# A change to a kernel

A Trainium2 kernel in raw Bass. Each change is traced through the code before it is run; then its result is given, and at the end why.

## The inputs

From the reference program:

~~~python
D_MODEL = 1024
BATCH = 1
SEQ = 1024
DEPTH = 1
MIX_WIDTH = D_MODEL
PLE_DIM = 256
DA_WIDTH = MIX_WIDTH // 2
DA_HEADS = 4
DA_V_DIM = DA_WIDTH // DA_HEADS
DA_HEAD_DIM = DA_V_DIM // 2
ROT_DIM = DA_HEAD_DIM // 4
ROPE_THETA = 500000.0
Q_BLOCK = 128
HG_WIDTH = MIX_WIDTH - DA_WIDTH
HG_HEADS = 4
HG_KEY_DIM = HG_WIDTH // HG_HEADS
HG_VAL_DIM = HG_WIDTH // HG_HEADS
CHUNK = 64
D_FF = 2816
CONV_WIDTH = 3
EPS = 1e-6
IN_SPLIT_SIZES = (
    DA_HEADS * 2 * DA_HEAD_DIM,
    DA_HEADS * 2 * DA_HEAD_DIM,
    DA_HEADS * DA_V_DIM,
    HG_HEADS * HG_KEY_DIM,
    HG_HEADS * HG_KEY_DIM,
    HG_HEADS * HG_KEY_DIM,
    HG_HEADS * HG_VAL_DIM,
    HG_HEADS * HG_VAL_DIM,
)
IN_COLS = sum(IN_SPLIT_SIZES)
IN_SPLIT_POINTS = tuple(int(c) for c in np.cumsum(IN_SPLIT_SIZES)[:-1])
HEAD_DIM = 64
CONV_HEADS = 4
ATTN_HEADS = 8
SGU_HEADS = 4
CONV_W = CONV_HEADS * HEAD_DIM
ATTN_W = ATTN_HEADS * HEAD_DIM
SGU_W = SGU_HEADS * HEAD_DIM
D_MIX = CONV_W + ATTN_W + SGU_W
def setup_inputs(seed=0):
    out = dict(first_inputs(seed))
    for name, value in second_inputs(seed + 1).items():
        if name != "x":
            out[name + "_2"] = value
    return out
def setup_inputs(seed=0):
    import zlib
    import numpy as np
    out = dict(_drawn_inputs(seed))
    spreads = {}
    factors = {'lam_q1': 64.0,
     'hg_lb_gamma': 3.104,
     'ffn_conv_b': 5.149,
     'norm_ple_g': 6.537,
     'q_norm_g_2': 5.144,
     'k_norm_g_2': 7.132,
     'sgu_norm_g_2': 6.376,
     'sgu_b_2': 4.696,
     'norm3_g_2': 36.358}
    for name, (base, spread) in spreads.items():
        noise = np.random.default_rng([zlib.crc32(name.encode()), seed]).standard_normal(out[name].shape)
        drawn = base * np.exp(spread * noise) if base else spread * noise
        out[name] = jnp.asarray(drawn.astype(out[name].dtype))
    for name, factor in factors.items():
        out[name] = (out[name] * factor).astype(out[name].dtype)
    return out
~~~

## The kernel

This version passes the check below. Parts that the changes do not touch are left out, as marked.

~~~python
import itertools
from contextlib import ExitStack
import numpy as np
import concourse.bass as bass
from concourse import mybir
F32 = mybir.dt.float32
F32R = mybir.dt.float32r
I32 = mybir.dt.int32
ALU = mybir.AluOpType
ACT = mybir.ActivationFunctionType
AX_X = mybir.AxisListType.X
P = 128
T = 1024
HALF = 512
KT = 8
FT = 22
# ... lines 17 to 74 left out
E_A22, E_S1, E_S3, E_A11, E_S2, E_A12, E_S4 = range(7)
# ... lines 76 to 80 left out
KFIN = (4, 5, 6, 7, 0, 1, 2, 3)
# ... lines 82 to 84 left out
KPAIR = KT // 2
SQ_POOL = (0, 6)
T_USED = (3, 6, 8, 10)
class Plan:
    def __init__(self, turn, n_pairs, depths, prior, order, late_order, switch):
        self.turn, self.n_pairs = turn, n_pairs
# ... lines 91 to 97 left out
        self.block0 = prior.block0 + 7 * len(prior.groups) if prior else 0
# ... lines 99 to 108 left out
        self.before = [max([m for m in range(n) if self.slot[m] == self.slot[n]], default=None)
                       for n in range(self.entries)]
# ... lines 111 to 125 left out
        self.full_end = n
# ... lines 127 to 148 left out
        for ms in self.groups:
            for jj, m in enumerate(ms):
# ... lines 151 to 168 left out
    def added(self, g, at_, c):
        return self.add0 + 28 * g + 4 * at_ + c + 1
    def bank(self, g, at_, c):
        return 4 * ((g + at_ + 1) % 2) + c
# ... lines 173 to 182 stand in the diff
TURN = (6.28125, float(_c2), float(np.float32(TWO_PI - 6.28125 - _c2)))
def half_no(u, hf):
    return 2 * u + hf + 1
SEGS = [seg for j in range(KT) for seg in
        ([(j, HALF * (j // 4), P * (j % 4 + 1), True)] + ([(j, 0, HALF, False)] if j >= 4 else []))]
NSEG = len(SEGS)
def filling(u0, n, slots, nk=KT, first=0, end=None):
    steps = [(u, hf, k) for u in range(u0, u0 + n) for hf in range(2) for k in range(nk)][first:end]
# ... lines 191 to 230 left out
def bass_two_blocks(nc, io):
    ctx = ExitStack()
    with ctx:
# ... lines 234 to 245 left out
        w_raw = at("w_raw", (2, T), 160 * KB)
        w_hi = at("w_hi", (2, T), 168 * KB, F32R)
# ... lines 248 to 349 left out
        class Operands:
            def __init__(self, name, places, squares, ring_at, stage_at, raw_at, sum_at):
                self.comb = [[at(f"{name}_comb{n}{j}", (4, HALF), pl[n] * KB, F32R) for n in range(2)]
                             for j, pl in enumerate(places)]
                self.stage = [at(f"{name}_stage{j}", (4, HALF), pl[1] * KB) for j, pl in enumerate(places)]
                self.lower = [[at(f"{name}_lower{n}{j}", T, pl[2 + n] * KB, F32R) for n in range(2)]
                              for j, pl in enumerate(places)]
                self.first = [[at(f"{name}_first{n}{j}", HALF, pl[4 + n] * KB, F32R) for n in range(2)]
                              for j, pl in enumerate(places)]
                self.square = [at(f"{name}_square{t}", T, squares[t] * KB) for t in range(2)]
                self.ring = [[at(f"{name}_ring{n}{r}", (3, HALF), o[n] * KB, F32R) for n in range(2)]
                             for r, o in enumerate(ring_at)]
                self.wait_ = [at(f"{name}_wait{r}", (3, HALF), o * KB) for r, o in enumerate(stage_at)]
                self.raw = [quarter] + [[at(f"{name}_raw{jj}{i}", HALF, o * KB)[:, :] for i, o in enumerate(os)]
                                        for jj, os in enumerate(raw_at)]
                self.sums = [asum, chunk] + [at(f"{name}_sum{jj}", HALF, o * KB) for jj, o in enumerate(sum_at)]
            def block(self, name, j, low):
                if name == "B11":
                    return self.first[j][low][:, :]
                if name in ("B21", "B22"):
                    c = HALF * (name == "B22")
                    return self.lower[j][low][:, c:c + HALF]
                return self.comb[j][low][:, COMB[name], :]
        quarter = [w_raw[:, i // 2, i % 2 * HALF:(i % 2 + 1) * HALF] for i in range(4)]
# ... lines 374 to 380 stand in the diff
                       ((88, 90, 92, 94),), ())
        hbuf = at("hbuf", (2, T), -15 * KB)
        hcomb = at("hcomb", (4, HALF), 112 * KB)
        late_sq = [of1.square, of2.square]
# ... lines 385 to 395 left out
        hidden = [nc.dram_tensor(f"hidden{ff.turn}", (ff.n_mids, P, 7, HALF), F32, kind="Internal").ap()
                  for ff in (FF1, FF2)]
# ... lines 398 to 401 left out
        w_in = [sem(f"w_in{s}") for s in range(2)]
        w_hi_done = sem("w_hi_done")
# ... lines 404 to 409 left out
        h_hi = sem("h_hi")
        h_lo = sem("h_lo")
# ... lines 412 to 495 left out
        f_full = sem("f_full")
        f_read = sem("f_read")
        p1_out = sem("p1_out")
        x_add = sem("x_add")
# ... lines 500 to 514 left out
        x_fin = sem("x_fin")
# ... lines 516 to 534 left out
        e_out = sem("e_out")
        block = ctx.enter_context(nc.Block())
        @block.sync
        def _(sp_):
            sp_.dma_start(vec[:, :], io["vec"]).then_inc(vec_in, 16)
            for k in range(KT):
                sp_.dma_start(x[:, k, :], io["x"][:, k, :]).then_inc(x_in[k], 16)
                if k < 2:
                    sp_.dma_start(w_raw[:, k, :], io["w_mix"][k]).then_inc(w_in[k], 16)
# ... lines 544 to 548 left out
            def load_mix(u):
                sp_.wait_ge(w_split, u - 1)
                sp_.dma_start(w_raw[:, u % 2, :], io["w_mix"][u]).then_inc(w_in[u % 2], 16)
# ... lines 552 to 602 left out
            def weights(name, u0, n, cols=(T, T), first=0, skip=0):
                src = io[name]
                def load(i, s, u):
                    sp_.wait_ge(w_split, u - 1)
                    sp_.dma_start(w_raw[:, s, 0:cols[s]],
                                  src[bass.ds(2 * i + s + skip, 1), :, 0:cols[s]].rearrange("u p n -> (u p) n")
                                  ).then_inc(w_in[s], 16)
# ... lines 610 to 612 left out
            def load_quarter(ff, name, q, i):
# ... lines 614 to 619 left out
                elif i == 1:
                    sp_.wait_ge(s_ready, ff.sum_no["pair", q - 1, E_S4])
                    if q == 1:
                        sp_.wait_ge(e_lo, ff.entry(0, E_A12) + 1)
# ... lines 624 to 634 left out
            for k in range(2 * KT):
                u = U_OUT + k
                sp_.wait_ge(w_split, u - 1)
                sp_.dma_start(w_raw[:, u % 2, 0:HALF], io["w_out"][k]).then_inc(w_in[u % 2], 16)
# ... lines 639 to 647 left out
            def load_down(ff, of, name, m, i):
# ... lines 649 to 668 left out
                else:
                    sp_.wait_ge(f_full, ff.done(q, E_S4 if jj > 1 else E_S1))
# ... lines 671 to 679 left out
            def load_block(ff, of, n):
# ... lines 681 to 685 left out
                if n >= 2:
                    sp_.wait_ge(block_lo, ff.block0 + n - 1)
                elif n:
                    sp_.wait_ge(f_full, ff.done(ff.n_pairs - 1, E_S4))
# ... lines 690 to 692 left out
            def load_emb(ff, name, v, h):
# ... lines 694 to 700 left out
                elif h:
                    sp_.wait_ge(e_lo, ff.entry(ff.n_pairs - 1, E_A22) + 1)
                    sp_.wait_ge(s_ready, ff.sum_no["pair", ff.n_pairs - 1, E_S1])
                else:
                    sp_.wait_ge(e_lo, ff.entry(ff.n_pairs - 1, E_S3) + 1)
                sp_.dma_start(quarter[2 + h], io[name][v, :, h * HALF:(h + 1) * HALF]
                              ).then_inc(quarter_in[2 + h], 16)
            def load_p(ff, name, k):
                sp_.wait_ge(f_full, ff.done(ff.n_pairs - 1, E_S1))
                sp_.dma_start(p_raw[k][:, :], io[name][:, k, :]).then_inc(p_in[k], 16)
            def feed_forward_weights(ff, of, first, second, p_name, emb_name, u0):
# ... lines 712 to 746 left out
                for u in range(u0, u0 + 2):
                    sp_.wait_ge(e_lo, (ff.emb_entry(1, 1) if u > u0 else ff.down_entry(ff.groups[-1][-1], E_S4)) + 1)
                    sp_.dma_start(w_raw[:, u % 2, :], io[emb_name][NE + u - u0]).then_inc(w_in[u % 2], 16)
# ... lines 750 to 761 left out
            for u in range(U_SB, U_OUT2):
# ... lines 763 to 766 left out
                sp_.dma_start(w_raw[:, u % 2, :], io["w_mix2"][u - U_SB]).then_inc(w_in[u % 2], 16)
# ... lines 768 to 772 left out
        def _(pool):
# ... lines 774 to 780 left out
            def split(u0, n, cols=(T, T)):
                def one_unit(u, s, turn, high_there, calm=None):
                    if not high_there:
                        if calm:
                            pool.wait_ge(w_ready, calm[0])
                        pool.wait_ge(w_in[s], 16 * (turn + 1))
                        pool.wait_ge(acc_full, half_no(u - 2, 1))
                        nc.gpsimd.tensor_tensor(w_hi[:, s, 0:cols[s]], w_raw[:, s, 0:cols[s]],
                                                zero.to_broadcast([P, cols[s]]), ALU.add).then_inc(w_hi_done, 1)
                    pool.wait_ge(w_hi_done, u + 1)
                    if calm:
                        pool.wait_ge(w_ready, calm[1])
                    nc.gpsimd.tensor_tensor(w_lo[:, s, 0:cols[s]], w_raw[:, s, 0:cols[s]],
                                            w_hi[:, s, 0:cols[s]].bitcast(F32), ALU.subtract).then_inc(w_split, 1)
# ... lines 795 to 806 left out
            def split_ahead(u):
                s = u % 2
                pool.wait_ge(w_in[s], 16 * (u // 2 + 1))
                pool.wait_ge(acc_full, half_no(u - 2, 1))
                nc.gpsimd.tensor_tensor(w_hi[:, s, :], w_raw[:, s, :], zero.to_broadcast([P, T]),
                                        ALU.add).then_inc(w_hi_done, 1)
                pool.wait_ge(w_hi_done, u + 1)
# ... lines 814 to 822 left out
            def lows_and_sums(ff, u0, cols, q):
                for u in range(u0, u0 + KT):
                    s = u % 2
                    pool.wait_ge(w_hi_done, u + 1)
                    nc.gpsimd.tensor_tensor(w_lo[:, s, 0:cols], w_raw[:, s, 0:cols],
                                            w_hi[:, s, 0:cols].bitcast(F32), ALU.subtract).then_inc(w_split, 1)
# ... lines 829 to 832 left out
            def low(ff, e, src):
                r = ff.place(e)
                pool.wait_ge(e_hi_done, e + 1)
                nc.gpsimd.tensor_tensor(ring(w_lo, r), src, ring(w_hi, r).bitcast(F32),
                                        ALU.subtract).then_inc(e_lo, 1)
            def feed_forward(ff, of, q1, u0):
                tt = nc.gpsimd.tensor_tensor
                def unit_low(u):
                    pool.wait_ge(w_hi_done, u + 1)
                    tt(w_lo[:, u % 2, :], w_raw[:, u % 2, :], w_hi[:, u % 2, :].bitcast(F32),
                       ALU.subtract).then_inc(w_split, 1)
# ... lines 844 to 849 left out
                for q in range(ff.n_pairs):
# ... lines 851 to 855 left out
                    elif ff.turn:
                        pool.wait_ge(e_lo, FF1.down_entry(FF1.groups[-1][0], E_S4) + 1)
# ... lines 858 to 886 left out
                def combine(m, i):
                    jj = ff.depth_of[m]
                    total, (q0, q1, q2, q3) = of.sums[jj][:, :], of.raw[jj]
                    if i == E_S1:
# ... lines 891 to 895 left out
                        elif jj == 0:
                            pool.wait_ge(e_lo, ff.entry(ff.n_pairs - 1, E_S4) + 1)
# ... lines 898 to 909 left out
                for ms in ff.groups:
                    for lows_of, sums_of in ((E_A22, E_S1), (E_A11, E_S3), (E_S1, E_S2), (E_A12, None),
                                             (E_S3, None), (E_S2, E_S4), (E_S4, None)):
                        for m in ms:
                            down_low(m, lows_of)
                        if sums_of is not None:
                            for m in ms:
                                combine(m, sums_of)
# ... lines 918 to 927 stand in the diff
            lows_and_sums(FF1, U_OUTH, HALF, Q_FFN)
            feed_forward(FF1, of1, Q_PLE, U_PLE)
            split(U_PLE + 2, U_SB - U_PLE)
            split_ahead(U_SB + 2)
# ... lines 932 to 934 left out
            lows_and_sums(FF2, U_OUT2, T, Q_2)
            feed_forward(FF2, of2, Q_3, U_PLE2)
            split(U_PLE2 + 2, KT - 2)
        @block.tensor
        def _(pe):
# ... lines 940 to 1000 left out
            def gemm_loop(u0, n, hi, lo, nk, wait_k=None, first=0):
                with pe.Fori(first, n // 2, 1) as i:
                    for s in range(2):
                        gemm(u0 + 2 * i + s, s, hi, lo, nk, wait_k if s == 0 else None)
# ... lines 1005 to 1049 left out
            def product_step(ff, of, q, i, j, bank, start, stop, done):
# ... lines 1051 to 1057 left out
                if done:
                    last.then_inc(f_full, 1)
# ... lines 1060 to 1074 left out
            def downward(ff, of, g, at_):
# ... lines 1076 to 1078 left out
                pe.wait_ge(block_lo, ff.block0 + n + 1)
                if n == 0:
                    pe.wait_ge(hid_ready, 22 + 2 * ff.n_pairs if ff.turn else ff.n_pairs)
                elif n == 1:
                    pe.wait_ge(e_out, 2 * KT * ff.turn + KT)
                    pe.wait_ge(f_read, 7 * (ff.pair0 + ff.n_pairs))
                for jj, m in enumerate(ms):
# ... lines 1086 to 1089 left out
                    for c in range(4):
                        if jj == 0 and n >= 2:
                            pe.wait_ge(x_add, ff.added(g, at_, c) - 8)
# ... lines 1093 to 1100 left out
                        if ends or c == 3:
                            last.then_inc(f_full, 1)
            def embed(ff, v):
                n = ff.pair0 + ff.n_pairs - 1
                for h in range(2):
                    r = ff.place(ff.emb_entry(v, h))
                    pe.wait_ge(e_lo, ff.emb_entry(v, h) + 1)
                    for t in range(2):
                        for hf in range(2):
                            e = KT * v + 4 * h + 2 * t + hf
                            if e - KT * v >= 3:
                                pe.wait_ge(e_out, 2 * KT * ff.turn + e - 2)
                            elif v:
                                pe.wait_ge(x_add, ff.added(len(ff.groups) - 1, 5, 3))
# ... lines 1115 to 1130 left out
            def feed_forward(ff, of, u_last, n_stat, ss_count):
# ... lines 1132 to 1143 left out
                pe.wait_ge(t_lo, t0 + 3 * KPAIR)
# ... lines 1145 to 1159 left out
            for k in range(KT + 2):
                if k < KT:
                    pe.wait_ge(h_lo, k + 1)
# ... lines 1163 to 1263 left out
            for h in range(HEADS):
# ... lines 1265 to 1321 left out
                for c in range(KT):
# ... lines 1323 to 1328 left out
                    for n, (lhs, rhs) in enumerate(parts):
# ... lines 1330 to 1345 left out
                gated_half(U_OUTH, hf, HEADS - 1)
            for u in range(U_OUTH + 1, U_OUTH + KT):
                for hf in range(2):
                    for k in range(HEADS):
# ... lines 1350 to 1359 stand in the diff
                row_sums(ss)
                for hf in range(2):
                    for k in range(KT):
                        if hf == 0 and k == 6:
                            row_bcast(n, 5)
                        k_step(u0 + 1, hf, k, 1, a_hi, a_lo, KT, 2 + hf)
                if turn:
                    gemm_loop(u0, KT, a_hi, a_lo, KT, first=1)
                    return
                gemm_loop(u0, KT - 2, a_hi, a_lo, KT, first=1)
                gemm(u0 + KT - 2, 0, a_hi, a_lo, KT)
                steps = [(0, 0), (0, 1), (1, 0), (1, 1)] + [(hf, k) for k in range(2, KT) for hf in range(2)]
                for hf, k in steps:
                    last = k_step(u0 + KT - 1, hf, k, 1, a_hi, a_lo, KT)
# ... lines 1374 to 1376 left out
            def first_unit(k):
                pe.wait_ge(h_lo, H_1 + k + 1)
# ... lines 1379 to 1539 left out
        def _(dve):
# ... lines 1541 to 1552 left out
            def leave(u, dst, first=0, bank=0):
                for hf in range(2):
                    dve.wait_ge(acc_full, half_no(u, hf))
                    tt(dst[:, first + hf * HALF:first + (hf + 1) * HALF], ps[:, bank + hf, :],
                       rstd[:, hf * HALF:(hf + 1) * HALF], ALU.mult).then_inc(acc_free, 1)
# ... lines 1558 to 1564 left out
            def prep(q, k, gain, xk, h):
                dve.wait_ge(h_hi, h + k + 1)
                stt(a_lo[:, k, :], xk, gain, a_hi[:, k, :].bitcast(F32), ALU.mult,
                    ALU.subtract).then_inc(h_lo, 1)
# ... lines 1569 to 1637 left out
            for k in range(KT):
                dve.wait_ge(x_in[k], 16)
                dve.wait_ge(h_hi, k + 1)
                stt(a_lo[:, k, :], x[:, k, :], col("norm_mix", k), a_hi[:, k, :].bitcast(F32), ALU.mult,
                    ALU.subtract).then_inc(h_lo, 1)
# ... lines 1643 to 1689 left out
            def low(h, t, m):
                dve.wait_ge(qk_high, 4 * h + 2 * (1 - t) + m + 1)
                r, o = slice(64 * m, 64 * m + 64), slice(64 * (1 - m), 64 * (1 - m) + 64)
                hi = (dkk if t else dqs)[h % 2][m][r, :].bitcast(F32)
                ins = tt(dkl[h % 2][r, :] if t else dqs[h % 2][m][o, :], dq[h % 2][r, t, :], hi, ALU.subtract)
                if m:
                    ins.then_inc(qk_low, 1)
# ... lines 1697 to 1767 left out
            def weights_low(u):
                dve.wait_ge(w_hi_done, u + 1)
# ... lines 1770 to 1930 left out
            def lower_low(of, which, jj, gain):
                k4 = jj + KPAIR
                dve.wait_ge(t_hi, 3 * (KPAIR * which + jj) + 2)
# ... lines 1934 to 1943 left out
            def out_projection(u0, turn, of, gain):
# ... lines 1945 to 1950 left out
                for n in range(KT):
# ... lines 1952 to 1957 left out
                    dve.wait_ge(acc_free, half_no(u0 + n, 1))
# ... lines 1959 to 1971 left out
            def add_down(ff, g, at_):
                i = DORD[at_]
                for c in range(4):
                    n = ff.added(g, at_, c)
                    row, hf = {E_S1: (c + KPAIR, 1), E_A12: (c, 0), E_S4: (c, 1)}.get(i, (c + KPAIR, 0))
                    dst = x[:, row, hf * HALF:(hf + 1) * HALF]
                    dve.wait_ge(f_full, ff.bank_done(g, at_, c))
                    if n - 4 > ff.add0:
                        dve.wait_ge(x_add, n - 4)
                    ends = i == E_S4 and g + 1 == len(ff.groups)
                    if ends:
                        tt(dst, dst, ps[:, ff.bank(g, at_, c), :], ALU.subtract).then_inc(x_add, 1)
                    else:
                        tt(dst, ps[:, ff.bank(g, at_, c), :], dst, ALU.add).then_inc(x_add, 1)
            def block_low(ff, of, n):
                g = n // 7
                if g < len(ff.groups):
                    d = len(ff.groups[g])
                    hi, lo = of.ring[n % 3]
                    dve.wait_ge(block_hi, ff.block0 + n + 1)
                    tt(lo[:, 0:d, :], of.wait_[n % 2][:, 0:d, :], hi[:, 0:d, :].bitcast(F32),
# ... lines 1993 to 2000 stand in the diff
                def low(k):
                    dve.wait_ge(h_hi, h + KFIN.index(k) + 1)
                    stt(a_lo[:, k, :], x[:, k, :], col(gain, k), a_hi[:, k, :].bitcast(F32), ALU.mult,
                        ALU.subtract).then_inc(h_lo, 1)
                nc.vector.memset(ss[:, :], 0.0).then_inc(ss_zero, 1)
                for g in range(len(ff.groups)):
                    for at_ in range(7):
# ... lines 2008 to 2026 stand in the diff
                t4, t1, t3, t2 = (hcomb[:, n, :] for n in range(4))
                if m:
                    dve.wait_ge(hid_out, 48 * m)
# ... lines 2030 to 2033 left out
            def lower_row(ff, q, between, first, second):
# ... lines 2035 to 2037 left out
                dve.wait_ge(f_full, ff.done(q, E_S2))
# ... lines 2039 to 2062 left out
            def gated_tile(q):
# ... lines 2064 to 2067 left out
                if q == 0:
                    lower_row(FF1, q, right, left, right)
# ... lines 2070 to 2073 left out
                else:
                    lower_row(FF1, q, right, gate_row[:, 0:HALF], gate_row[:, HALF:T])
                    tt(gate, gate_row, rstd[:, :], ALU.mult).then_inc(gated, 1)
                dve.wait_ge(f_full, FF1.done(q, E_A12))
                tt(uv[:, 0, :], ps[:, bk[E_A12], :], rstd[:, 0:HALF], ALU.mult).then_inc(f_read, 1)
                dve.wait_ge(f_full, FF1.done(q, E_S4))
# ... lines 2080 to 2082 left out
                if q:
                    step(ins)
                else:
                    ins.then_inc(gated, 1)
# ... lines 2087 to 2092 stand in the diff
                tt(hbuf[:, q % 2, :], conv, uv_row, ALU.mult).then_inc(hid_ready, 1)
                dve.wait_ge(hid_ready, q + 1)
# ... lines 2095 to 2105 stand in the diff
            row_inverse(N_PLE, 1.0 / T)
            def final_low(k):
                dve.wait_ge(h_hi, H_1 + k + 1)
                stt(a_lo[:, k, :], x[:, k, :], dcol("fin_n1", k), a_hi[:, k, :].bitcast(F32), ALU.mult,
                    ALU.subtract).then_inc(h_lo, 1)
# ... lines 2111 to 2114 left out
            def embedding(u0, turn, rs):
# ... lines 2116 to 2119 left out
                dve.wait_ge(e_out, 2 * KT * (turn + 1))
                for k in range(KT):
# ... lines 2122 to 2124 left out
                    leave(u0 + k, pad_a[:, 0, :], 0, 2 if k == 1 else 0)
# ... lines 2126 to 2256 left out
            leave(U_SU, gu[:, 0, :])
# ... lines 2258 to 2268 left out
            out_projection(U_OUT2, 3, of2, "norm2")
            def squared_tiles(q):
                n = FF1.n_pairs + 2 * q
                f = 7 * (FF2.pair0 + q)
                bk = BANK if q else BANK_FIRST
                left, right = pad[:, 0:HALF], pad[:, HALF:T]
                if q == 0:
                    lower_row(FF2, q, right, left, right)
                    row_inverse(N_2, 1.0 / T)
# ... lines 2278 to 2283 stand in the diff
                dve.wait_ge(f_full, FF2.done(q, E_S4))
                tt(upper if q else uv[:, 1, :], ps[:, bk[E_S4], :], uv[:, 1, :], ALU.add).then_inc(f_read, 1)
                dve.wait_ge(f_read, f + 7)
                stt(uv[:, 1, :], upper if q else uv[:, 1, :], 0.0, rstd[:, HALF:T], ALU.max, ALU.mult).then_inc(hid_ready, 1)
                dve.wait_ge(hid_sq, 2 * q + 2)
# ... lines 2289 to 2297 stand in the diff
            downs(FF2, of2, H_3, "norm3")
            row_inverse(N_3, 1.0 / T)
            embedding(U_PLE2, 1, 6)
        @block.scalar
        def _(act):
            def av(out, in_, f, **kw):
                return nc.scalar.activation(out, in_, f, **kw)
# ... lines 2305 to 2316 left out
            def prep(q, k, gain, xk):
                av(a_hi[:, k, :], xk, ACT.Copy, scale=gain).then_inc(h_hi, 1)
# ... lines 2319 to 2327 left out
            def keep_rstd(n, bank=5):
                act.wait_ge(st_bc, bc_no(n))
                av(rstd[:, :], banks(bank), ACT.Copy).then_inc(rstd_ready, 1)
# ... lines 2331 to 2342 left out
            def first_high(k):
                act.wait_ge(x_in[k], 16)
                av(a_hi[:, k, :], x[:, k, :], ACT.Copy, scale=col("norm_mix", k)).then_inc(h_hi, 1)
# ... lines 2346 to 2352 left out
            for k in range(2):
                first_high(k)
                act.wait_ge(w_in[k], 16)
                av(w_hi[:, k, :], w_raw[:, k, :], ACT.Copy).then_inc(w_hi_done, 1)
# ... lines 2357 to 2375 left out
            def turned(h, qt, r):
# ... lines 2377 to 2380 left out
                av(dwt[:, r, :], ps[:, 6, :], ACT.Copy).then_inc(wt_ready, 1)
                if r == 0 and qt == 4:
                    output_half(h, 0)
            def output_half(h, hf):
                act.wait_ge(o_mm, KT * h + 4 * hf + 4)
                av(mix[:, h, hf * HALF:(hf + 1) * HALF], ps[:, 7, :], ACT.Copy).then_inc(o_out, 1)
            def high_q(h, m):
                act.wait_ge(qk_ready, 2 * h + 2)
                r = slice(64 * m, 64 * m + 64)
                av(dqs[h % 2][m][r, :], dq[h % 2][r, 0, :], ACT.Copy).then_inc(qk_high, 1)
            def high_k(h, m):
# ... lines 2392 to 2394 left out
                av(dkk[h % 2][m][r, :], dq[h % 2][r, 1, :], ACT.Copy).then_inc(qk_high, 1)
            def value_rows(h):
# ... lines 2397 to 2399 left out
                av(dvt[:, :, :], banks(4).rearrange("p (c e) -> p c e", c=KT), ACT.Copy).then_inc(v_ready, 1)
# ... lines 2401 to 2405 left out
            for m in range(2):
                r = slice(64 * m, 64 * m + 64)
                av(dqz[m][r, :], dq[0][r, 0, :], ACT.Copy).then_inc(z_in, 16)
# ... lines 2409 to 2433 left out
            def mix_high(k, hi):
                act.wait_ge(mix_ready, max(k + 1, HEADS))
                av(hi[:, :], mix[:, k, :], ACT.Copy).then_inc(f_hi, 1)
            def weights_high(u):
                act.wait_ge(w_in[u % 2], 16 * (u // 2 + 1))
                act.wait_ge(acc_full, half_no(u - 2, 1))
                av(w_hi[:, u % 2, :], w_raw[:, u % 2, :], ACT.Copy).then_inc(w_hi_done, 1)
            for h in range(HEADS):
# ... lines 2442 to 2452 left out
                av(hvt[:, :, :], banks(2).rearrange("p (c e) -> p c e", c=KT), ACT.Copy).then_inc(v_ready, 1)
                if h + 1 < HEADS:
                    weights_high(u + 5)
                for l in range(LEVELS):
                    for g in range(2):
# ... lines 2458 to 2462 left out
                        av(hkd_flat[:, g * HALF:(g + 1) * HALF].rearrange("p (n h t) -> p n h t", h=2, t=hs),
                           halves(hk, l, g * HALF, HALF), ACT.Copy).then_inc(k_joined, 1)
# ... lines 2465 to 2469 left out
                for d in range(2):
# ... lines 2471 to 2473 left out
                    av(hkd[:, :, :], banks(2).rearrange("p (c e) -> p c e", c=KT),
                       ACT.Copy).then_inc(kdt_ready, 1)
# ... lines 2476 to 2485 left out
                av(mix[:, HEADS + h, :], banks(6), ACT.Copy).then_inc(ho_out, 1)
# ... lines 2487 to 2489 left out
            def rounded(first, last, m):
                act.wait_ge(mix_ready, m)
                for k in range(first, last):
                    av(b_hi[:, k, :], mix[:, k, :], ACT.Copy).then_inc(f_hi, 1)
# ... lines 2494 to 2507 left out
            def highs(of, jj, gain):
                av(of.first[jj][0][:, :], x[:, jj, 0:HALF], ACT.Copy, scale=col(gain, jj)).then_inc(t_hi, 1)
                av(of.lower[jj][0][:, :], x[:, jj + KPAIR, :], ACT.Copy, scale=col(gain, jj + KPAIR)).then_inc(t_hi, 1)
            def output_weights_high(u, cols):
                act.wait_ge(w_split, u)
                act.wait_ge(w_in[u % 2], 16 * (u // 2 + 1))
                act.wait_ge(acc_full, half_no(u - 2, 1))
                av(w_hi[:, u % 2, 0:cols], w_raw[:, u % 2, 0:cols], ACT.Copy).then_inc(w_hi_done, 1)
            def combined_high(of, which, jj):
                act.wait_ge(t_stage, KPAIR * which + jj + 1)
                av(of.comb[jj][0][:, :, :], of.stage[jj][:, :, :], ACT.Copy).then_inc(t_hi, 1)
            def round_embedding(turn, k):
                act.wait_ge(p_in[k], 16 * (turn + 1))
                av(e_hi[:, k, :], p_raw[k][:, :], ACT.Copy).then_inc(p_hi, 1)
            def leave_embedding(turn, e):
                k, hf = e // 2, e % 2
                act.wait_ge(e_mm, 2 * KT * turn + e + 1)
                av(emb[k][:, hf * HALF:(hf + 1) * HALF], ps[:, (FF1, FF2)[turn].emb_bank(e), :], ACT.Copy).then_inc(e_out, 1)
            def entry_high(ff, of, e):
# ... lines 2527 to 2531 left out
                if before is not None:
# ... lines 2533 to 2535 left out
                    else:
                        act.wait_ge(f_full, ff.full[held])
# ... lines 2538 to 2550 left out
                av(ring(w_hi, ff.place(e)), src, ACT.Copy).then_inc(e_hi_done, 1)
            def copy_first(ff, q):
                act.wait_ge(f_full, ff.done(q, E_A11))
# ... lines 2554 to 2560 left out
                av(uv[:, 0, :], ps[:, bk[E_A11], :], ACT.Copy).then_inc(p1_out, 1)
# ... lines 2562 to 2567 left out
            def squares(q):
                for k, src in enumerate((pad[:, 0:T], uv_row)):
                    act.wait_ge(hid_ready, FF1.n_pairs + 2 * q + k + 1)
                    if k == 0:
                        act.wait_ge(hid_out, 48 * (FF2.mid0 + q))
                    av(hbuf[:, k, :], src, ACT.Square).then_inc(hid_sq, 1)
            def block_high(ff, of, n):
                g, at_ = divmod(n, 7)
# ... lines 2576 to 2588 stand in the diff
                last = ff.n_pairs - 1
                for q in range(ff.n_pairs):
                    for i in range(7):
                        if q == 1 and i == E_A22:
                            keep_rstd(n_stat, 2)
                        if q and i == (E_A22 if q > 1 else E_S3):
                            first_part(q - 1)
                        if q and i == (E_S1 if q > 1 else E_A11):
                            second_part(q - 1)
                        if i == (E_S2 if q else E_S1):
# ... lines 2599 to 2605 stand in the diff
                            for n in range(max(2 * i, SQ_POOL[ff.turn]) + 2, min(2 * i + 4, KT)):
# ... lines 2607 to 2612 stand in the diff
                second_part(last)
                leave_embedding(ff.turn, 2)
                leave_embedding(ff.turn, 3)
                block_high(ff, of, 1)
# ... lines 2617 to 2620 left out
                block_high(ff, of, 2)
                for g, ms in enumerate(ff.groups):
                    for at_, i in enumerate(DORD):
                        for m in ms:
                            entry_high(ff, of, ff.down_entry(m, i) + 4)
                        block_high(ff, of, 7 * g + at_ + 3)
            def ends(ff, q, gain, u0):
                def high(k):
                    if k < KPAIR:
                        act.wait_ge(x_add, ff.added(len(ff.groups) - 1, 6, k))
                    else:
                        act.wait_ge(x_fin, 2 * ff.turn + k // 2 - 1)
                    av(a_hi[:, k, :], x[:, k, :], ACT.Copy, scale=col(gain, k)).then_inc(h_hi, 1)
                def square(n):
                    if n > 1:
                        act.wait_ge(ss_ready, q + n - 1)
                    av(sq[:, n % 2, 0:T], x[:, KFIN[n], :], ACT.Square).then_inc(sq_ready, 1)
                def leave(n):
                    leave_embedding(ff.turn, KT + n)
# ... lines 2640 to 2670 stand in the diff
            entry_high(FF1, of1, 0)
            for n in range(KT):
                if n + 2 < KT:
                    output_weights_high(U_OUTH + n + 2, HALF)
                elif n == KT - 2:
                    entry_high(FF1, of1, 1)
                else:
                    act.wait_ge(acc_full, half_no(U_OUTH + n, 1))
                    entry_high(FF1, of1, 3)
                act.wait_ge(acc_free, half_no(U_OUTH + n, 1))
                if n % 2:
                    highs(of1, n // 2, "norm_ffn")
                elif n:
                    combined_high(of1, 0, n // 2 - 1)
                if n == KT - 2:
                    entry_high(FF1, of1, 2)
            combined_high(of1, 0, KPAIR - 1)
            for n in range(2):
                late_square(0, n)
            feed_forward(FF1, of1, N_FFN, first_tap, gelu)
            ends(FF1, Q_PLE, "norm_ple", U_PLE)
            def final_high(k):
                if k < KT - 1:
                    act.wait_ge(a_free, k + 1)
                av(a_hi[:, k, :], x[:, k, :], ACT.Copy, scale=dcol("fin_n1", k)).then_inc(h_hi, 1)
            def embedding(u0, turn, n):
                row_sqrt(n)
                keep_rstd(n)
                for k in range(KT):
                    for hf in range(2):
                        c = slice(hf * HALF, (hf + 1) * HALF)
                        act.wait_ge(acc_free, half_no(u0 + k, hf))
# ... lines 2703 to 2742 left out
            def turned_weights(p, n, hh):
# ... lines 2744 to 2748 left out
                av(swt[:, 2 * (s % 2) + hh, 0:w], ps[:, 6, 0:w], ACT.Copy).then_inc(swt_ready, 1)
            def out_rows(p, n):
                j, _, _, masked = SEGS[n]
                if j % 4 == 3 and (j < 4 or not masked):
                    act.wait_ge(so_mm, 2 * (NSEG * p + n) + 2)
                    c = slice(j // 4 * HALF, (j // 4 + 1) * HALF)
                    av(mix[:, 2 + p, c], ps[:, 7, :], ACT.Copy).then_inc(so_out, 1)
            def square(p, t):
                act.wait_ge(acc_free, half_no(U_SB + 3 * p + t, 1))
                act.wait_ge(st_sum, N_QK + p)
                av((c_buf, ss)[t][:, :], sk[p % 2][:, t, :], ACT.Square).then_inc(sq_qk, 1)
            for p in range(HEADS):
                if p == 0:
# ... lines 2762 to 2764 left out
                    av(rstd_f[:, :], banks(2), ACT.Copy).then_inc(xf_ready, 1)
                    head_sqrt(N_QK)
                    act.wait_ge(x_out, 16 * KT)
                for n in range(NSEG + 2):
# ... lines 2769 to 2773 left out
                    if n == 0:
                        act.wait_ge(sv_tr, p + 1)
                        av(svt[:, :, :], banks(6).rearrange("p (c e) -> p c e", c=KT),
                           ACT.Copy).then_inc(sv_ready, 1)
# ... lines 2778 to 2802 left out
            for j in range(2):
                act.wait_ge(g_tr, j + 1)
                av(gvt[:, j, :, :], banks(6 - 4 * j).rearrange("p (c e) -> p c e", c=KT),
                   ACT.Copy).then_inc(gt_ready, 1)
            for j in range(2):
# ... lines 2808 to 2813 left out
                else:
                    act.wait_ge(xf_ready, 1)
                    av(rstd[:, :], rstd_f[:, :], ACT.Copy).then_inc(xf_ready, 1)
# ... lines 2817 to 2937 left out
~~~

## The check

Each version is built for the chip and then run in the instruction-level simulator with its race detector on. The run must end, and the outputs must be finite and agree with the reference within bounds. A version can fail by a data race, a semaphore race, a deadlock, NaN or inf, wrong values, a read of memory that it has not written, or a refusal by the build. The simulator fills memory that was never written with NaN and refuses most reads of bytes that still belong to an earlier tile. The race detector takes semaphore waits and drains, with what follows from them, as order. Queue order serves between TensorE's matmuls and transposes, except in the row-tile case below; on another engine it does not order a compute instruction's write after an earlier compute instruction's read, whatever the distance. It also counts as data races, when nothing orders them, two engines on one PSUM bank and 32-partition quadrant, reads included; two matmuls from different row tiles of one tiling mode into one bank and quadrant; and two Pool instructions in which different Q7 cores both read or both write the same 16 partitions, the cores being counted from each operand's start partition. A wait on an engine's compute instruction covers its earlier compute instructions. Most reads of SBUF or PSUM bytes last written under another tensor's name are refused, padding included.

## Change 1, to the kernel above

~~~diff
--- before.py
+++ after.py
@@ -173,10 +173,10 @@
     def emb_bank(self, e):
         if e < KT:
             return e % 3
-        return (((2, 3, 0), (4, 5, 6))[self.turn])[(e - KT) % 3]
+        return ((4, 5, 6))[(e - KT) % 3]
     def emb_done(self, v, h):
         return 2 * KT * self.turn + KT * v + 4 * h + 4
-FF1 = Plan(0, FT, (2, 2, 2, 2, 3), None, (1, 3, 0, 2), (1, 3, 2, 0), 18)
+FF1 = Plan(0, FT, (3, 3, 3, 2), None, (1, 3, 0, 2), (1, 3, 2, 0), 18)
 FF2 = Plan(1, FT2 // 2, (2,) * 8, FF1, (0, 2, 1, 3), (0, 1, 2, 3), 13)
 MAGIC = 1.5 * 2.0**23
 _c2 = np.floor((TWO_PI - 6.28125) * 2.0**20) / 2.0**20
@@ -374,7 +374,7 @@
         chunk = at("chunk", HALF, TMP + 8256 + 2048)
         asum = at("asum", HALF, TMP + 8256)
         of1 = Operands("fa", ((0, 8, 32, 36, 40, 42), (120, 24, 64, 44, 84, 86), (48, 104, 16, 92, 20, 22),
-                              (56, 96, 76, 68, 72, 74)), (112, 116), ((24, 48), (0, 8), (56, 16)), (-7, 32),
+                              (56, 96, 76, 68, 72, 74)), (112, 116), ((0, 8), (56, 16), (24, 48)), (-7, 32),
                        ((80, 82, 88, 90), (40, 42, 44, 46)), (84,))
         of2 = Operands("fb", ((0, 8, 16, 20, 24, 26), (28, 36, 44, 48, 52, 54), (56, 96, 72, 76, 64, 66),
                               (104, 120, 80, 84, 68, 70)), (88, 92), ((28, 36), (0, 8), (56, 44)), (-7, 16),
@@ -918,10 +918,9 @@
                 for h in range(2):
                     low(ff, ff.emb_entry(1, h), quarter[2 + h])
                 for k in range(KT):
-                    if k == 6:
-                        unit_low(u0)
+                    if k in (1, 4):
+                        unit_low(u0 + k // 4)
                     sums_of_squares(q1, k)
-                unit_low(u0 + 1)
             split(U_DA, 6)
             pool.wait_ge(w_split, U_OUT)
             split(U_OUT, KT, (HALF, HALF))
@@ -1350,10 +1349,10 @@
                         gated_half(u, hf, k)
             feed_forward(FF1, of1, U_OUTH + KT - 1, N_FFN, Q_FFN + KT)
             def embedding(n, q0, h0, u0, turn):
-                for hf in range(2):
-                    for at_, k in enumerate(KFIN):
-                        if hf == 0:
-                            pe.wait_ge(h_lo, h0 + at_ + 1)
+                pe.wait_ge(e_out, 2 * KT * turn + KT + 6)
+                for at_, k in enumerate(KFIN):
+                    pe.wait_ge(h_lo, h0 + at_ + 1)
+                    for hf in range(2):
                         k_step(u0, hf, k, 0, a_hi, a_lo, KT, at_=at_)
                 pe.wait_ge(e_out, 2 * KT * (turn + 1))
                 pe.wait_ge(ss_ready, q0 + KT)
@@ -1993,8 +1992,7 @@
                        ALU.subtract).then_inc(block_lo, 1)
             x11, x12 = x[:, 0:KPAIR, 0:HALF], x[:, 0:KPAIR, HALF:T]
             x21, x22 = x[:, KPAIR:KT, 0:HALF], x[:, KPAIR:KT, HALF:T]
-            def differences(j):
-                r = slice(2 * j, 2 * j + 2)
+            def differences(r):
                 step(tt(x12[:, r, :], x22[:, r, :], x12[:, r, :], ALU.subtract))
                 step(tt(x22[:, r, :], x21[:, r, :], x22[:, r, :], ALU.subtract))
             def downs(ff, of, h, gain):
@@ -2008,19 +2006,15 @@
                         if g + 1 == len(ff.groups) and at_ == 6:
                             for j in range(2):
                                 r = slice(2 * j, 2 * j + 2)
-                                dve.wait_ge(x_add, ff.added(g, 5, 3))
+                                dve.wait_ge(x_add, ff.added(g, 5, 2 * j + 1))
                                 tt(x22[:, r, :], x21[:, r, :], x22[:, r, :], ALU.subtract).then_inc(x_fin, 1)
                             dve.wait_ge(x_fin, 2 * ff.turn + 2)
                             for j in range(2):
                                 r = slice(2 * j, 2 * j + 2)
                                 step(tt(x12[:, r, :], x22[:, r, :], x12[:, r, :], ALU.subtract))
-                            low(4)
-                            low(5)
                         add_down(ff, g, at_)
                         block_low(ff, of, 7 * g + at_ + 3)
-                low(6)
-                low(7)
-                for k in range(KPAIR):
+                for k in KFIN:
                     low(k)
             def hidden_sums(m):
                 b11, b12, b21, b22 = (hbuf[:, n // 2, n % 2 * HALF:(n % 2 + 1) * HALF] for n in range(4))
@@ -2087,6 +2081,8 @@
                 dve.wait_ge(tap_first, q + 1)
                 step(stt(conv, gate, col("conv_w1", q), conv, ALU.mult, ALU.add))
                 stt(conv, pad[:, 2:T + 2], col("conv_w2", q), conv, ALU.mult, ALU.add).then_inc(conv_done, 1)
+                if q in (2, 4, 6, 8):
+                    differences(slice(q // 2 - 1, q // 2))
                 dve.wait_ge(act_done, q + 1)
                 if q > 1:
                     dve.wait_ge(hid_out, 48 * (q // 2))
@@ -2095,11 +2091,8 @@
                 if q % 2:
                     hidden_sums(q // 2)
             for q in range(FF1.n_pairs):
-                if q in (2, 3):
-                    differences(q - 2)
-                if q + 1 == FF1.n_pairs:
-                    block_low(FF1, of1, 0)
                 gated_tile(q)
+            block_low(FF1, of1, 0)
             block_low(FF1, of1, 1)
             block_low(FF1, of1, 2)
             downs(FF1, of1, H_PLE, "norm_ple")
@@ -2278,6 +2271,8 @@
                     dve.wait_ge(rstd_ready, 5)
                 else:
                     lower_row(FF2, q, right, gate_row[:, 0:HALF], gate_row[:, HALF:T])
+                    if q + 1 == FF2.n_pairs:
+                        block_low(FF2, of2, 0)
                 stt(pad[:, 0:T], gate_row if q else pad[:, 0:T], 0.0, rstd[:, :], ALU.max, ALU.mult).then_inc(hid_ready, 1)
                 dve.wait_ge(f_full, FF2.done(q, E_A12))
                 stt(uv[:, 0, :], ps[:, bk[E_A12], :], 0.0, rstd[:, 0:HALF], ALU.max, ALU.mult).then_inc(f_read, 1)
@@ -2289,9 +2284,7 @@
                 hidden_sums(FF2.mid0 + q)
             for q in range(FF2.n_pairs):
                 if q in (2, 3):
-                    differences(q - 2)
-                if q + 1 == FF2.n_pairs:
-                    block_low(FF2, of2, 0)
+                    differences(slice(2 * q - 4, 2 * q - 2))
                 squared_tiles(q)
             block_low(FF2, of2, 1)
             block_low(FF2, of2, 2)
@@ -2576,13 +2569,13 @@
                 if g >= len(ff.groups):
                     return
                 d = len(ff.groups[g])
-                if n == 0:
+                if n == 0 and ff.turn:
                     act.wait_ge(f_full, ff.done(ff.n_pairs - 1, E_S3))
                 elif n < 3:
                     act.wait_ge(f_full, ff.done(ff.n_pairs - 1, E_S4))
                 else:
                     act.wait_ge(f_full, ff.bank_done((n - 3) // 7, (n - 3) % 7, 3))
-                loads = (ff.block0 + n) // 2 if ff.turn == 0 else 18 - n % 2 + n // 2
+                loads = (ff.block0 + n) // 2
                 act.wait_ge(block_in[n % 2], 16 * (loads + 1))
                 av(of.ring[n % 3][0][:, 0:d, :], of.wait_[n % 2][:, 0:d, :], ACT.Copy).then_inc(block_hi, 1)
             def feed_forward(ff, of, n_stat, first_part, second_part):
@@ -2599,7 +2592,7 @@
                             copy_first(ff, q)
                         if q == last and i in (E_S2, E_A12):
                             round_embedding(ff.turn, i - E_S2)
-                        if q == last and i == E_A12:
+                        if ff.turn and q == last and i == E_A12:
                             block_high(ff, of, 0)
                         entry_high(ff, of, ff.entry(q, i) + 4)
                         if q == 0 and i <= E_S3:
@@ -2607,6 +2600,8 @@
                                 late_square(ff.turn, n)
                         if q == 0 and i == E_S4:
                             row_sqrt(n_stat)
+                if ff.turn == 0:
+                    block_high(ff, of, 0)
                 first_part(last)
                 leave_embedding(ff.turn, 0)
                 leave_embedding(ff.turn, 1)
@@ -2640,31 +2635,24 @@
                 for k in range(4, KT):
                     high(k)
                 square(0)
+                act.wait_ge(w_in[0], 16 * (u0 // 2 + 1))
+                act.wait_ge(f_full, ff.full_end)
+                av(w_hi[:, 0, :], w_raw[:, 0, :], ACT.Copy).then_inc(w_hi_done, 1)
                 leave(0)
-                high(0)
-                leave(1)
-                high(1)
-                leave(2)
-                high(2)
-                leave(3)
-                high(3)
-                leave(4)
+                for k in range(KPAIR):
+                    high(k)
+                    leave(k + 1)
                 square(1)
                 leave(5)
                 square(2)
                 leave(6)
-                act.wait_ge(w_in[0], 16 * (u0 // 2 + 1))
-                act.wait_ge(f_full, ff.full_end)
-                av(w_hi[:, 0, :], w_raw[:, 0, :], ACT.Copy).then_inc(w_hi_done, 1)
                 square(3)
                 leave(7)
-                square(4)
-                square(5)
-                square(6)
                 act.wait_ge(w_in[1], 16 * (u0 // 2 + 1))
                 act.wait_ge(e_mm, ff.emb_done(1, 1))
                 av(w_hi[:, 1, :], w_raw[:, 1, :], ACT.Copy).then_inc(w_hi_done, 1)
-                square(7)
+                for n in range(4, KT):
+                    square(n)
             output_weights_high(U_OUTH, HALF)
             mix_high(KT - 1, mg_hi[3])
             output_weights_high(U_OUTH + 1, HALF)
~~~

### Trace

1. Hunks in order.
   - `emb_bank`: both turns use banks 4, 5, 6 for v=1. FF1 depths go from (2,2,2,2,3) to (3,3,3,2).
   - `of1` ring offsets (KB) are rotated.
   - Pool: `unit_low(u0)` and `unit_low(u0+1)` move to k=1 and k=4.
   - PE `embedding`: a new `e_out` wait, and the k loop becomes outermost.
   - DVE: `differences` takes a slice and is spread over q=2,4,6,8; the `x_fin` waits are finer; lows follow the last `add_down`; `block_low(...,0)` moves in both turns.
   - ACT: `block_high` 0 of FF1 moves after the pair loop; `loads` is simplified; in `ends`, `w_hi[:,0]` comes before `leave(0)`.

2. Does `((4, 5, 6))[(e-KT)%3]` index properly? The doubled parentheses are still a tuple, so e=8,9,10,11 give 4,5,6,4. `bank(g,at_,c) = 4*((g+at_+1)%2)+c`: FF1's last group is now g=3. at_=5 gives 9%2=1, banks 4-7; at_=6 gives 10%2=0, banks 0-3. The first three v=1 products wait for `x_add >= added(3,5,3)`, when banks 4-7 have been read. Later ones wait for `e_out` of e-3. FF2 (g=7) has the same parity. Closed.

3. Depth sums: 3+3+3+2=11, as 2*4+3=11, so the 77 down entries stay. `block0` of FF2 becomes 28. Loads per staging slot in FF1 are 14 and 14. For FF2 n=0, `loads=14`, a wait for 16*15; n=1 gives 14 and n=2 gives 15. Each matches its slot's next load. The old 18/17 split came from 35 blocks. Closed.

4. Ring capacity: `(3, HALF)` is 6 KB and d=3 fits; `wait_` is also three deep. of1 has `sums[2]` at 84 and `raw[2]` at 40-48, so jj=2 exists. Group 0 now uses jj=2 while the pair operands have just died: `first` of j=0 at 40,42, `lower1` of j=1 at 44-48, `first0` of j=1 at 84. `load_down` waits `ff.done(q, E_S4 if jj > 1 else E_S1)`, so the jj=2 load follows the last product, and the Pool sum follows that load. Successive groups now reuse raw[2]; the waits for reuse lie partly in left-out lines and cannot be checked.

5. Could that S4 wait on SP starve the last pair? The entry for (last,S4) is made by ACT at i=2 through `entry(q,i)+4`, before `round_embedding` at i=4. PE can reach S4 even if `load_p` comes later in SP's queue. No cycle appears.

6. Ring rotation: ring[0] is now (0,8), ring[1] (56,16), ring[2] (24,48). Block 0 lands on comb0/comb1 of j=0. `block_high` for n=0 in FF1 now falls to the `n < 3` branch, waiting done(last,E_S4), so all pair products are over. FF1's last blocks are n=25, 26, 27: rings 1, 2, 0, at (56,16), (24,48), (0,8). Formerly n=32, 33, 34 used (56,16), (24,48), (0,8). The end of the phase has the same places as before, so later writes of `a_hi` meet the same layout.

7. Finer `x_fin`: j=0 waits `added(g,5,1)`, then reads x21, x22 rows 4,5. at_=5 is S2, writing `(c+KPAIR, 0)`: c=0,1 are rows 4,5. j=1 waits c=3, rows 6,7. x22 was written by S1 at an earlier at_, covered by the same counter. Data order holds. ACT's `high(4)`, `high(5)` wait for `x_fin`, which DVE raises after `add_down` of at_=5 has waited for all four c of block 26 on ring[2]; block 27's products on ring[0] may still be unfinished. Does `a_hi` row 4 or 5 overlap 0-6 or 8-14 KB? The `a_hi` address is left out. With a base of 0, rows 4,5 are 16-24 KB and clear of it; rows 6,7 wait for `x_fin` 2. This remains a risk, not a finding.

8. `w_hi[:,0]` is now written before any v=1 embedding has left; formerly it came after `leave(6)`. Does embedding entry (1,0) live in slot 0? Its source is `quarter[2+h]`, in w_raw slot 1. Place numbers are hidden, but with a cycle of four over 7*22+2+77+2=235 entries, late order (1,3,2,0) gives entries 233,234 places 3,2, slot 1. The last downs 231,232 get 0,1, slot 0, and `act.wait_ge(f_full, ff.full_end)` covers them. FF2, with 16 pairs and 16 mids, has 228 entries, and 226,227 give 2,3. The w_raw load of slot 0 waits for the last down low. Consistent.

9. Does that wait deadlock ACT? PE's last downs need `block_lo`, `x_add` and entries, none of which needs `leave(0)` unless `embed(ff,1)` is issued before them. The Pool lows for emb(1,h) follow every down low, and the entries are numbered after; PE's call is left out but should follow that order. `high(4..7)` need only `x_fin`, given before at_=6.

10. Squares and Pool: sums 0, low u0, sums 1-3, low u0+1, sums 4-7. ACT: square 0, w_hi 0, squares 1-3, w_hi 1, squares 4-7. `square(n)` needs `ss_ready` q+n-1: square(3) needs sums 0 and 1, which need w_hi 0, already issued. w_hi 1 needs `emb_done(1,1)`, served by leaves up to 7. No cycle.

11. PE start of u0: banks 0 and 1 were read by `add_down` at_=6, c=0,1. The first `h_lo` wait is on `low(4)`, now after all `add_down` calls on DVE, and a wait on an instruction covers its earlier ones. Unit u0+1 in banks 2,3 is covered too. The matmuls of two halves interleave across two banks; the Trainium skill's page on PSUM puts `first_mm` clearing at one bank × quadrant, so neither half disturbs the other. `e_out >= KT+6` is reached at `leave(5)`, with no dependence on PE's unit u0. Row sums still wait for all `e_out`.

12. DVE lows in KFIN order wait `h_hi` h+index+1; ACT's order is 4,5,6,7,0,1,2,3. They match.

13. `differences(slice(q//2-1, q//2))` for q=2,4,6,8 gives rows 0..3 once each, each x12 update before its x22 update, each through `step`. FF2 gives slices 0:2 and 2:4. All come before the downs. The moved call stands after `conv_done` is raised and before the `act_done` wait; ACT's gelu needs nothing from it.

14. `block_low` 0. FF1: ACT's `block_high` 0 precedes `first_part(last)` and needs `block_in` and S4 only; DVE reaches `block_low` after `gated_tile`, which ACT serves next. FF2: DVE waits inside the last tile after `lower_row`; ACT's `block_high` 0 needs E_S3 and `p_in`, not the last tile's `hid_ready`. No cycle.

15. Weighing: no printed line gives a fault. The riskiest access is ACT's early write of `w_hi[:,0]`, closed by `act.wait_ge(f_full, ff.full_end)` with the v=1 entries in slot 1. What remains is hidden reuse waits for jj=2 and the `a_hi` address; a race there would be the likeliest failure. The forecast is a pass.

Verdict before the run: it passes the check (chance of passing: 75 in 100).

### Result

The version passed the check. It also gave the right result on a Trainium2 chip.

## Why change 1 passed

A near version failed with a data race:

~~~text
RaceCondition: Single-core race (core 0)
WRITE(a_hi_49) without proper synchronization with prior op READ(fa_ring00_211) which is PE instruction #6669, but this WRITE is only synchronized with PE instructions through #6657.
Prior Instruction I-11636 :  PE Matmult out=[dt.float32@ps_set+1536:[[4096, 128], [1, 512]]] in=[dt.float32r@fa_ring00_211_set:[[1536, 128], [1, 512]], dt.float32r@w_lo_57_set+384:[[2048, 128], [1, 128]]] start_tensor_calc=False stop_tensor_calc=False tile_size=(128, 128) tile_position=(0, 0)  update:S[f_full]++1
[cut]
~~~

From that version to this one (the hunks that bear on the fault; 15 others are left out):

~~~diff
--- before.py
+++ after.py
@@ -375,5 +375,5 @@
         asum = at("asum", HALF, TMP + 8256)
         of1 = Operands("fa", ((0, 8, 32, 36, 40, 42), (120, 24, 64, 44, 84, 86), (48, 104, 16, 92, 20, 22),
-                              (56, 96, 76, 68, 72, 74)), (112, 116), ((24, 48), (0, 8), (56, 16)), (-7, 32),
+                              (56, 96, 76, 68, 72, 74)), (112, 116), ((0, 8), (56, 16), (24, 48)), (-7, 32),
                        ((80, 82, 88, 90), (40, 42, 44, 46)), (84,))
         of2 = Operands("fb", ((0, 8, 16, 20, 24, 26), (28, 36, 44, 48, 52, 54), (56, 96, 72, 76, 64, 66),
~~~

The easiest place to break is ACT's early `high(k)` for k = 4 to 7. It waits only on `x_fin`, which DVE raises before the `add_down` of `at_` 6, so it can write `a_hi` while PE still multiplies the last down block.

FF1's depths (3, 3, 3, 2) give 28 blocks. The last is n = 27, and 27 % 3 picks ring 0. The new table puts ring 0 at (0, 8) KB, where the 35-block kernel had block 34 (ring 1). The line that keeps it right is `((0, 8), (56, 16), (24, 48))`.

The near version kept `((24, 48), (0, 8), (56, 16))`, so block 27 lay at 24 KB. The message fits: the matmul reads `fa_ring00`, writes offset 1536 (bank 3, c = 3) and raises `f_full`. #6669 is 12 past #6657, which is four c of three matmuls, so it is likely the end of the jj = 0 pass of `at_` 6. The write is likely `high(6)`; the base of `a_hi` is not printed.

Rows 0 to 3 now come after ACT's own wait on `ff.full_end`. The deciding rule, from the check and the message, is that a write needs a semaphore path from every PE read of those bytes.

The trace in hindsight. The forecast was right. Step 6 decided it: it worked out rings 1, 2, 0 for blocks 25 to 27 and found the same end layout as before. It did not say what the unrotated table would break. Step 7 looked at block 26 and left the `a_hi` address open; the result settles that doubt in the simulator, as it does the unseen reuse waits for jj = 2 in step 4. Step 8 rested on hidden entry places, and step 9 on the unseen place of PE's `embed` call.

To carry over. When the number of blocks through a modulo ring changes, recompute which slot holds the last blocks, and check that slot's address against early writers whose wait covers only the preceding step.
